# A change to a kernel

A Trainium2 kernel in Tile for eight cores. Each change is traced through the code before it is run; then its result is given, and at the end why.

## The reference

~~~python
import jax, jax.numpy as jnp
from jax import lax
import numpy as np
D_MODEL = 1024
BATCH = 1
SEQ = 1024
DEPTH = 1
N_META = 16
HEAD_DIM = 64
MIX_WIDTH = D_MODEL
W_A = MIX_WIDTH // 2
W_B = MIX_WIDTH - W_A
N_HEADS_A = W_A // HEAD_DIM
N_HEADS_B = W_B // HEAD_DIM
CONV_A_WIDTH = 3
CONV_B_WIDTH = 31
IN_PROJ_WIDTH = 3 * W_A + 2 * W_B
D_FF = ((8 * D_MODEL // 3 + 255) // 256) * 256
RMS_EPS = 1e-6
LN_EPS = 1e-5
kernel_name = "hybrid_shortconv_conformer_block"
def rms_norm(x, g):
    xf = x.astype(jnp.float32)
    y = xf * lax.rsqrt(jnp.mean(xf * xf, axis=-1, keepdims=True) + RMS_EPS)
    return (y * g.astype(jnp.float32)).astype(x.dtype)
def layer_norm(x, g, b):
    xf = x.astype(jnp.float32)
    mu = jnp.mean(xf, axis=-1, keepdims=True)
    var = jnp.mean(jnp.square(xf - mu), axis=-1, keepdims=True)
    y = (xf - mu) * lax.rsqrt(var + LN_EPS)
    return (y * g.astype(jnp.float32) + b.astype(jnp.float32)).astype(x.dtype)
def causal_depthwise_conv(u, w):
    k = w.shape[0]
    return lax.conv_general_dilated(
        u, w[:, None, :].astype(u.dtype),
        window_strides=(1,), padding=[(k - 1, 0)],
        dimension_numbers=("NWC", "WIO", "NWC"),
        feature_group_count=u.shape[-1])
def mixer(xn, w_in, conv_a_w, conv_b_w, conv_b_bias, ln_b_gain, ln_b_bias, w_out):
    h = jnp.einsum("btd,de->bte", xn, w_in)
    b_gate, c_gate, h_a, glu_val, glu_gate = jnp.split(
        h, [W_A, 2 * W_A, 3 * W_A, 3 * W_A + W_B], axis=-1)
    y_a = b_gate * causal_depthwise_conv(c_gate * h_a, conv_a_w)
    g = glu_val * jax.nn.sigmoid(glu_gate)
    z = causal_depthwise_conv(g, conv_b_w) + conv_b_bias.astype(g.dtype)
    y_b = jax.nn.silu(layer_norm(z, ln_b_gain, ln_b_bias))
    y = jnp.concatenate([y_a, y_b], axis=-1)
    return jnp.einsum("bte,ed->btd", y, w_out)
def swiglu(xn, w_gate, w_up, w_down):
    a = jnp.einsum("btd,df->btf", xn, w_gate)
    u = jnp.einsum("btd,df->btf", xn, w_up)
    return jnp.einsum("btf,fd->btd", jax.nn.silu(a) * u, w_down)
def setup_float32(seed: int = 0) -> dict:
    key = jax.random.key(0)
    ks = jax.random.split(key, 20)
    f32 = jnp.float32
    def nrm(k, shape, scale):
        return jax.random.normal(k, shape, f32) * scale
    def gain(k, n):
        return jnp.ones((DEPTH, n), f32) + 0.05 * jax.random.normal(k, (DEPTH, n), f32)
    return {
        "x": jax.random.normal(ks[0], (BATCH, SEQ, D_MODEL), f32),
        "meta_tokens": nrm(ks[1], (N_META, D_MODEL), 1.0),
        "pre_mix_norm": gain(ks[2], D_MODEL),
        "w_in": nrm(ks[3], (DEPTH, D_MODEL, IN_PROJ_WIDTH), D_MODEL ** -0.5),
        "conv_a_w": nrm(ks[4], (DEPTH, CONV_A_WIDTH, W_A), CONV_A_WIDTH ** -0.5),
        "conv_b_w": nrm(ks[5], (DEPTH, CONV_B_WIDTH, W_B), CONV_B_WIDTH ** -0.5),
        "conv_b_bias": nrm(ks[6], (DEPTH, W_B), 0.02),
        "ln_b_gain": gain(ks[7], W_B),
        "ln_b_bias": nrm(ks[8], (DEPTH, W_B), 0.02),
        "w_out": nrm(ks[9], (DEPTH, MIX_WIDTH, D_MODEL), MIX_WIDTH ** -0.5),
        "post_mix_norm": gain(ks[10], D_MODEL),
        "pre_ffn_norm": gain(ks[11], D_MODEL),
        "w_gate": nrm(ks[12], (DEPTH, D_MODEL, D_FF), D_MODEL ** -0.5),
        "w_up": nrm(ks[13], (DEPTH, D_MODEL, D_FF), D_MODEL ** -0.5),
        "w_down": nrm(ks[14], (DEPTH, D_FF, D_MODEL), D_FF ** -0.5),
        "post_ffn_norm": gain(ks[15], D_MODEL),
    }
def reference_float32(x, meta_tokens, pre_mix_norm, w_in, conv_a_w, conv_b_w, conv_b_bias,
              ln_b_gain, ln_b_bias, w_out, post_mix_norm, pre_ffn_norm,
              w_gate, w_up, w_down, post_ffn_norm):
    b = x.shape[0]
    meta = jnp.broadcast_to(meta_tokens[None].astype(x.dtype), (b, N_META, x.shape[-1]))
    h = jnp.concatenate([meta, x], axis=1)
    for l in range(DEPTH):
        mix = mixer(rms_norm(h, pre_mix_norm[l]), w_in[l], conv_a_w[l], conv_b_w[l],
                    conv_b_bias[l], ln_b_gain[l], ln_b_bias[l], w_out[l])
        h = h + rms_norm(mix, post_mix_norm[l])
        ff = swiglu(rms_norm(h, pre_ffn_norm[l]), w_gate[l], w_up[l], w_down[l])
        h = h + rms_norm(ff, post_ffn_norm[l])
    return h[:, N_META:, :]
_drawn_inputs = setup_float32
def setup_float32(seed=0):
    import zlib
    import numpy as np
    out = dict(_drawn_inputs(seed))
    spreads = {}
    factors = {'conv_b_bias': 3.372, 'ln_b_bias': 6.503}
    for name, (base, spread) in spreads.items():
        noise = np.random.default_rng([zlib.crc32(name.encode()), seed]).standard_normal(out[name].shape)
        drawn = base * np.exp(spread * noise) if base else spread * noise
        out[name] = __import__('jax').numpy.asarray(drawn.astype(out[name].dtype))
    for name, factor in factors.items():
        out[name] = (out[name] * factor).astype(out[name].dtype)
    return out
def setup_inputs():
    return {k: jnp.asarray(v).astype(jnp.bfloat16) for k, v in setup_float32(0).items()}
def reference(**inputs):
    out = reference_float32(**{k: v.astype(jnp.float32) for k, v in inputs.items()})
    return jax.tree.map(lambda v: v.astype(jnp.bfloat16), out)
~~~

## The kernel

This version passes the check below.

~~~python
import ml_dtypes
import numpy as np
import concourse.bass as bass
from concourse import mybir
from concourse.libnrt import logical_to_physical_core_id
from concourse.replica_groups import get_dma_mask_from_physical
BF = mybir.dt.bfloat16
F32 = mybir.dt.float32
I32 = mybir.dt.int32
ACT = mybir.ActivationFunctionType
ALU = mybir.AluOpType
POOL = mybir.EngineType.Pool
SP = mybir.EngineType.SP
ACTE = mybir.EngineType.Activation
D = 1024
TOK = 128
HALO = 32
NT = TOK + HALO
DFF = 1408
KT = D // 128
FT = DFF // 128
RMS_EPS = 1e-6
LN_EPS = 1e-5
ARMS = 256
def input_shard_spec():
    return {
        "w_gate": (None, None, "hbm"),
        "w_up": (None, None, "hbm"),
        "w_down": (None, "hbm", None),
    }
def core_of(arm, rank):
    logical = arm.logical - arm.logical % 8 + rank
    me = int(arm) % 128
    phys = logical_to_physical_core_id(logical, arm.node_id_4)
    return phys % 8, get_dma_mask_from_physical(me, phys)
def constants():
    p = np.arange(128)[:, None]
    ident = (p == np.arange(128)[None]).astype(np.float32)
    ident2 = (p % 64 == np.arange(64)[None]).astype(np.float32)
    blk = (p // 64 == np.arange(128)[None] // 64) / 512.0
    sel = np.zeros((128, 2, 33), np.float32)
    for pi in range(2):
        for m in range(32):
            k = 30 - (m - pi)
            if 0 <= k <= 30:
                sel[k, pi, m] = 0.5
        sel[31, pi, 32] = 1.0
    hal = np.zeros((128, 32), np.float32)
    for t in range(32):
        hal[t, t] = 1.0
    for t in range(16):
        hal[32 + t, 16 + t] = 1.0
    return np.concatenate([ident, ident2, blk, sel.reshape(128, 66), hal], axis=1).astype(ml_dtypes.bfloat16)
def kernel(tc, ins, outs):
    nc = tc.nc
    V, S, G, T = nc.vector, nc.scalar, nc.gpsimd, nc.tensor
    with (
        tc.manual_schedule(),
        tc.sbuf_pool(name="const", bufs=1) as cp,
        tc.sbuf_pool(name="wts", bufs=1) as wp,
        tc.sbuf_pool(name="act", bufs=1) as ap,
        tc.sbuf_pool(name="work", bufs=3) as kp,
        tc.sbuf_pool(name="tiny", bufs=4) as tp,
        tc.psum_pool(name="psum", bufs=8) as pp,
    ):
        def psum(shape, dt=F32):
            return pp.tile(shape, dt, tag="ps", name="ps")
        const_t = nc.inline_tensor(constants(), name="const_bf")
        masks = np.ones((8, 48), np.float32)
        masks[0, :32] = 0.0
        masks[1:, 32:] = 0.0
        mask_t = nc.inline_tensor(masks, name="halo_masks")
        cst = cp.tile([128, 418], BF, name="cst")
        ident, ident2, blk = cst[:, 0:128], cst[:, 128:192], cst[:, 192:320]
        sel = cst[0:32, 320:386].rearrange("k (a m) -> k a m", a=2)
        hal = cst[0:48, 386:418]
        cmb = cp.tile([128, 256], F32, name="cmb")
        w_in = wp.tile([128, 5, KT, 512], BF, name="w_in", tag="early")
        w_in_src = ins["w_in"][0].rearrange("(k p) (s e) -> p s k e", p=128, s=5)
        w_out = wp.tile([128, KT, D], BF, name="w_out")
        w_out_src = ins["w_out"][0].rearrange("(k p) d -> p k d", p=128)
        w_g = wp.tile([128, KT, DFF], BF, name="w_g")
        w_u = wp.tile([128, KT, DFF], BF, name="w_u")
        gsrc = ins["w_gate"][0].rearrange("(k p) f -> p k f", p=128)
        usrc = ins["w_up"][0].rearrange("(k p) f -> p k f", p=128)
        xt = ap.tile([128, D], BF, name="xt")
        xhm = ap.tile([48, D], BF, name="xhm")
        msk = cp.tile([48, 1], F32, name="msk")
        x2 = ins["x"][0]
        for arm in tc.SwitchCoreId([SP], n=ARMS):
            r = arm.logical % 8
            nc.sync.dma_start(out=xt[:], in_=x2[r * TOK:(r + 1) * TOK, :])
        for arm in tc.SwitchCoreId([ACTE], n=ARMS):
            r = arm.logical % 8
            h = (r * TOK + (D - HALO)) % D
            S.dma_start(out=xhm[0:HALO, :], in_=x2[h:h + HALO, :])
            S.dma_start(out=msk[:], in_=mask_t[r:r + 1, :].rearrange("o p -> p o"))
        S.dma_start(out=cst[:], in_=const_t[:, :])
        S.dma_start(out=xhm[HALO:48, :], in_=ins["meta_tokens"][:, :])
        hg = [ap.tile([128, 512], BF, name=f"hg{o}") for o in range(2)]
        wbn = cp.tile([32, 512], BF, name="wbn")
        prm = cp.tile([5, 512], BF, name="prm")
        gns = cp.tile([8, 128], BF, name="gns")
        G.dma_start(out=gns[:], in_=ins["pre_mix_norm"][0].rearrange("(k p) -> k p", p=128))
        gpm, gpr = [cp.tile([128, 512], BF, name=nm) for nm in ("gpm", "gpr")]
        for t, nm in ((gpm, "post_mix_norm"), (gpr, "pre_ffn_norm")):
            V.memset(t[:], 0.0)
            for h in range(2):
                G.dma_start(out=t[h * 64:(h + 1) * 64:32, :],
                            in_=ins[nm][0:1, h * 512:(h + 1) * 512].broadcast_to([2, 512]))
        G.dma_start(out=wbn[0:31, :], in_=ins["conv_b_w"][0])
        G.dma_start(out=wbn[31:32, :], in_=ins["conv_b_bias"][0:1, :])
        G.dma_start(out=prm[0:3, :], in_=ins["conv_a_w"][0])
        G.dma_start(out=prm[3:4, :], in_=ins["ln_b_gain"][0:1, :])
        G.dma_start(out=prm[4:5, :], in_=ins["ln_b_bias"][0:1, :])
        for lo, hi in ((0, 2), (2, 4), (4, 8)):
            nc.sync.dma_start(out=w_in[:, 4, lo:hi], in_=w_in_src[:, 4, lo:hi])
        for s in (3, 1, 2, 0):
            for c in (slice(0, 256), slice(256, 512)):
                nc.sync.dma_start(out=w_in[:, s, :, c], in_=w_in_src[:, s, :, c])
        def halves(name, src, parts=2):
            t = cp.tile([128, D // parts], BF, name=name)
            for h in range(parts):
                n = 128 // parts
                nc.sync.dma_start(
                    out=t[h * n:(h + 1) * n, :],
                    in_=src[0:1, h * (D // parts):(h + 1) * (D // parts)].broadcast_to([n, D // parts]))
            return t
        for lo, hi in ((0, 4), (4, 6), (6, 8)):
            nc.sync.dma_start(out=w_out[:, lo:hi], in_=w_out_src[:, lo:hi])
        def ffn_loads(*cols):
            for lo, hi in cols:
                for w, src in ((w_g, gsrc), (w_u, usrc)):
                    for k in range(0, KT, 2):
                        nc.sync.dma_start(out=w[:, k:k + 2, lo:hi], in_=src[:, k:k + 2, lo:hi])
        ffn_loads((0, 256), (256, 512))
        ones = cp.tile([128, 128], BF, name="ones")
        V.memset(ones[:], 1.0)
        eps = cp.tile([128, 2], F32, name="eps")
        V.memset(eps[:, 0:1], RMS_EPS)
        V.memset(eps[:, 1:2], LN_EPS)
        mhalf = cp.tile([128, 1], F32, name="mhalf")
        V.memset(mhalf[:], -0.5)
        ss0 = cp.tile([128, 4], F32, name="ss0")
        V.memset(ss0[:], 1.0)
        junk_a = cp.tile([128, 8], F32, name="junk_a")
        tables = []
        def act_table(fn):
            tables.append(fn)
            S.activation(junk_a[:, len(tables) - 1:len(tables)], eps[:, 0:1], fn)
        act_table(ACT.Sqrt)
        def keep_warm(n):
            warm = psum([128, 128])
            for _ in range(n):
                T.matmul(warm[:], ones[:], ones[:], start=True, stop=True)
        keep_warm(32)
        xn = ap.tile([128, D], BF, name="xn")
        junk1 = kp.tile([128, D], BF, tag="junk", name="junk", bufs=1)
        S.activation(junk1[:, 0:512], xt[:, 0:512], ACT.Square, accum_out=ss0[:, 0:1])
        V.scalar_tensor_tensor(out=xn[:, 0:512], in0=xt[:, 512:1024], scalar=1.0, in1=xt[:, 512:1024],
                               op0=ALU.mult, op1=ALU.mult, accum_out=ss0[:, 1:2])
        V.tensor_scalar(out=ss0[:, 2:3], in0=ss0[:, 1:2], scalar1=1.0 / D, scalar2=RMS_EPS,
                        op0=ALU.mult, op1=ALU.add)
        rt0 = cp.tile([128, 2], F32, name="rt0")
        rs0 = cp.tile([128, 2], F32, name="rs0")
        gcol_ps = psum([128, 8])
        T.matmul(gcol_ps[:], gns[:], ident[0:8, 0:8], start=True, stop=True)
        keep_warm(8)
        gcol = cp.tile([128, 8], F32, name="gcol")
        S.activation(rt0[:, 0:1], ss0[:, 0:1], ACT.Sqrt, scale=1.0 / D, bias=ss0[:, 2:3])
        V.reciprocal(rs0[:, 0:1], rt0[:, 0:1])
        xhn = ap.tile([48, D], BF, name="xhn")
        for h in range(2):
            cs_ = slice(h * 512, (h + 1) * 512)
            V.tensor_scalar(out=xn[:, cs_], in0=xt[:, cs_], scalar1=rs0[:, 0:1], scalar2=None, op0=ALU.mult)
        V.tensor_copy(out=gcol[:], in_=gcol_ps[:])
        junk1 = kp.tile([128, D], BF, tag="junk", name="junk", bufs=1)
        S.activation(junk1[0:48, :], xhm[:], ACT.Square, accum_out=ss0[0:48, 3:4])
        S.activation(rt0[0:48, 1:2], ss0[0:48, 3:4], ACT.Sqrt, scale=1.0 / D, bias=eps[0:48, 0:1])
        xT = ap.tile([128, KT, NT], BF, name="xT")
        tp0, tp1, tph = psum([128, 4, 128]), psum([128, 4, 128]), psum([128, KT, HALO])
        for k in range(KT):
            T.matmul((tp1 if k % 2 else tp0)[:, k // 2, :], xn[:, k * 128:(k + 1) * 128], ident,
                     start=True, stop=True)
        V.tensor_tensor(out=xT[:, 0:4:2, HALO:], in0=tp0[:, 0:2],
                        in1=gcol[:, 0:4:2].unsqueeze(2).broadcast_to([128, 2, 128]), op=ALU.mult)
        for k in (1, 3, 5, 7):
            S.activation(xT[:, k, HALO:], tp1[:, k // 2, :], ACT.Copy, scale=gcol[:, k:k + 1])
        V.tensor_tensor(out=xT[:, 4:8:2, HALO:], in0=tp0[:, 2:4],
                        in1=gcol[:, 4:8:2].unsqueeze(2).broadcast_to([128, 2, 128]), op=ALU.mult)
        V.reciprocal(rs0[0:48, 1:2], rt0[0:48, 1:2])
        V.tensor_scalar(out=xhn[:], in0=xhm[:], scalar1=rs0[0:48, 1:2], scalar2=msk[:],
                        op0=ALU.mult, op1=ALU.mult)
        for t in (gpm, gpr):
            V.stream_shuffle(t[:].bitcast(F32), t[:].bitcast(F32), [0] * 32)
        tap = psum([128, 8, 33])
        def halo_T():
            for k in range(KT):
                T.matmul(tph[:, k, :], xhn[:, k * 128:(k + 1) * 128], hal, start=True, stop=True)
            V.tensor_tensor(out=xT[:, :, 0:HALO], in0=tph[:], in1=gcol[:].unsqueeze(2).broadcast_to([128, KT, HALO]),
                            op=ALU.mult)
        toe = wp.tile([128, 8, 16, 2, 64], BF, name="toe", tag="toe")
        def build_toe(g, eng):
            eng.tensor_tensor(
                out=toe[:, g].rearrange("p j o (c d) -> p (j o) c d", d=2),
                in0=wt2[:, g].unsqueeze(2).broadcast_to([128, 32, 32, 2]),
                in1=ident2.rearrange("p (c d) -> p c d", d=2).unsqueeze(1).broadcast_to([128, 32, 32, 2]),
                op=ALU.mult,
            )
        def in_proj(sec, g, off):
            ps = psum([128, NT])
            for k in range(KT):
                T.matmul(ps[:, off:], w_in[:, sec, k, g * 128:(g + 1) * 128], xT[:, k, off:],
                         start=(k == 0), stop=(k == KT - 1))
            return ps
        gg = ap.tile([128, 8, NT // 2], BF, name="gg")
        gates = [psum([128, NT]) for _ in range(4)]
        def gate(k, c):
            for g in range(4):
                T.matmul(gates[g][:, c], w_in[:, 4, k, g * 128:(g + 1) * 128], xT[:, k, c],
                         start=(k == 0), stop=(k == KT - 1))
        wt2 = cp.tile([128, 8, 32, 2], BF, name="wt2")
        zbias = cp.tile([128, 8], F32, name="zbias")
        def taps():
            for pi in range(2):
                for g in range(8):
                    T.matmul(tap[pi * 64:(pi + 1) * 64, g, :], wbn[:, g * 64:(g + 1) * 64], sel[:, pi, :],
                             start=True, stop=True)
            S.copy(out=wt2[:], in_=tap[:, :, 0:32].unsqueeze(3).broadcast_to([128, 8, 32, 2]))
            S.copy(out=zbias[:].unsqueeze(2), in_=tap[:, :, 32:33])
            act_table(ACT.Tanh)
        for k in range(KT):
            gate(k, slice(HALO, NT))
            if k == 2:
                taps()
            if k == 5:
                halo_T()
        for k in range(KT):
            gate(k, slice(0, HALO))
        build_toe(6, G)
        build_toe(7, G)
        for h in range(2):
            G.tensor_copy(out=cmb[:, h * 64:(h + 1) * 64], in_=ident2)
        for a in range(4):
            r = slice(a * 32, (a + 1) * 32)
            G.tensor_copy(out=cmb[r, 128:256].rearrange("p (b c) -> p b c", b=4),
                          in_=ident[r, r].unsqueeze(1).broadcast_to([32, 4, 32]))
        xr = [ap.tile([128, 512], BF, name=f"xr{o}") for o in range(2)]
        xg = [ap.tile([128, 512], F32, name=f"xg{o}") for o in range(2)]
        gmr = ap.tile([128, 512], F32, name="gmr")
        for o in range(2):
            for h in range(2):
                G.tensor_copy(out=xr[o][h * 64:(h + 1) * 64, :],
                              in_=xt[o * 64:(o + 1) * 64, h * 512:(h + 1) * 512])
        G.tensor_mul(gmr[:], gpm[:], gpr[:])
        G.tensor_mul(xg[0][:], xr[0][:], gpr[:])
        th = []
        for g in range(4):
            t = ap.tile([128, NT], BF, name=f"th{g}")
            S.activation(t[:], gates[g][:], ACT.Tanh, scale=0.5)
            th.append(t)
        act_table(ACT.Sqrt)
        def glu_b(g):
            ps = in_proj(3, g, 0)
            for hh in range(2):
                rows = slice(hh * 64, (hh + 1) * 64)
                for p in range(2):
                    V.scalar_tensor_tensor(
                        out=gg[p * 64:(p + 1) * 64, 2 * g + hh, :],
                        in0=th[g][rows, p::2], scalar=1.0, in1=ps[rows, p::2],
                        op0=ALU.add, op1=ALU.mult)
        build_toe(0, V)
        build_toe(1, V)
        build_toe(2, V)
        glu_b(0)
        glu_b(1)
        build_toe(3, V)
        glu_b(2)
        glu_b(3)
        build_toe(4, V)
        cs = []
        A0 = HALO - 2
        for g in range(4):
            pc = in_proj(1, g, A0)
            t = ap.tile([128, NT], BF, name=f"cs{g}")
            S.copy(out=t[:, A0:], in_=pc[:, A0:])
            cs.append(t)
        pps = psum([128, 4, 5])
        for g in range(4):
            T.matmul(pps[:, g, :], prm[:, g * 128:(g + 1) * 128], ident[0:5, 0:5], start=True, stop=True)
        pcol = cp.tile([128, 4, 5], F32, name="pcol")
        S.copy(out=pcol[:], in_=pps[:])
        z = ap.tile([128, 8, 64], BF, name="z")
        zq = ap.tile([128, 8, 64], BF, name="zq")
        NB = HALO // 2
        def conv(q):
            for g in ((0, 1, 2, 3) if q == 0 else (6, 7, 4, 5)):
                pz = psum([128, 64])
                for j in range(16):
                    T.matmul(pz[:], toe[:, g, j].rearrange("p o c -> p (o c)"),
                             gg[:, g, NB - j:NB - j + 64], start=(j == 0), stop=(j == 15))
                S.activation(z[:, g, :], pz[:], ACT.Identity, bias=zbias[:, g:g + 1])
        conv(0)
        build_toe(5, V)
        S.activation(zq[:, 0:4], z[:, 0:4], ACT.Square)
        ya = [ap.tile([128, TOK], F32, name=f"ca{g}") for g in range(4)]
        for gp in (0, 2):
            us = []
            for g in (gp, gp + 1):
                ph = in_proj(2, g, A0)
                u = kp.tile([128, NT], BF, tag="u", name="u")
                V.tensor_mul(u[:, A0:], cs[g][:, A0:], ph[:, A0:])
                us.append(u)
            for g, u in zip((gp, gp + 1), us):
                S.activation(ya[g][:], u[:, A0:NT - 2], ACT.Copy, scale=pcol[:, g, 0:1])
            for j in (1, 2):
                for g, u in zip((gp, gp + 1), us):
                    V.scalar_tensor_tensor(out=ya[g][:], in0=u[:, A0 + j:NT - 2 + j], scalar=pcol[:, g, j:j + 1],
                                           in1=ya[g][:], op0=ALU.mult, op1=ALU.add)
        conv(1)
        S.activation(zq[:, 4:8], z[:, 4:8], ACT.Square)
        pst = psum([128, 2, 64])
        def stats(lo, hi):
            for g in range(lo, hi):
                T.matmul(pst[:, 0, :], blk, z[:, g, :], start=(g == 0), stop=(g == 7))
        def stats2(lo, hi):
            for g in range(lo, hi):
                T.matmul(pst2[:], blk, zq[:, g, :], start=(g == 0), stop=(g == 7))
        pst2 = psum([128, 64])
        yT = ap.tile([128, 8, TOK], BF, name="yT")
        pbs = []
        def b_proj(g):
            pb = psum([128, TOK])
            for k in range(KT):
                T.matmul(pb[:], w_in[:, 0, k, g * 128:(g + 1) * 128], xT[:, k, HALO:],
                         start=(k == 0), stop=(k == KT - 1))
            bs = kp.tile([128, TOK], BF, tag="bs", name="bs", bufs=4)
            return pb, bs
        def b_evac(g, pb, bs, eng):
            if eng is S:
                S.copy(out=bs[:], in_=pb[:])
            else:
                V.tensor_copy(out=bs[:], in_=pb[:])
            G.tensor_mul(yT[:, g, :], ya[g][:], bs[:])
        mu = pst[:, 0, :]
        m2 = ap.tile([128, 64], F32, name="m2")
        zc = ap.tile([128, 8, 64], F32, name="zc")
        var = ap.tile([128, 64], F32, name="var")
        sd = ap.tile([128, 64], F32, name="sd")
        rs = ap.tile([128, 64], F32, name="rs")
        zn = ap.tile([128, 8, 64], BF, name="zn")
        stats(0, 4)
        stats2(0, 4)
        b_evac(0, *b_proj(0), S)
        stats(4, 8)
        stats2(4, 8)
        S.activation(m2[:], mu, ACT.Square)
        V.tensor_sub(var[:], pst2[:], m2[:])
        V.tensor_scalar(out=var[:], in0=var[:], scalar1=0.0, scalar2=None, op0=ALU.max)
        V.tensor_sub(zc[:], z[:], mu.unsqueeze(1).broadcast_to([128, 8, 64]))
        b_evac(1, *b_proj(1), S)
        S.activation(sd[:], var[:], ACT.Sqrt, bias=eps[:, 1:2])
        act_table(ACT.Silu)
        V.reciprocal(rs[:], sd[:])
        b_evac(2, *b_proj(2), V)
        pb3 = b_proj(3)
        for gp in range(2):
            g4 = slice(gp * 4, (gp + 1) * 4)
            V.tensor_mul(zn[:, g4, :], zc[:, g4, :], rs[:].unsqueeze(1).broadcast_to([128, 4, 64]))
            if gp == 0:
                b_evac(3, *pb3, V)
        def shuffle(gp):
            zs = psum([128, 2, 2, 64])
            for p in range(2):
                for hh in range(2):
                    T.matmul(zs[hh * 64:(hh + 1) * 64, :, p, :], ident[:, p * 64:(p + 1) * 64],
                             zn[:, gp * 4 + hh:(gp + 1) * 4:2, :], start=True, stop=True)
            for j in range(2):
                g = gp * 2 + j
                S.activation(yT[:, 4 + g, :].rearrange("c (t p) -> c t p", p=2),
                             zs[:, j].rearrange("c p t -> c t p"), ACT.Silu,
                             scale=pcol[:, g, 3:4], bias=pcol[:, g, 4:5])
        late = wp.tile([128, 5 * KT * 512], BF, name="late", tag="early")
        w_d = late[:, 0:FT * D].rearrange("p (i d) -> p i d", i=FT)
        aT = late[:, FT * D:FT * (D + 256)].rearrange("p (i t) -> p i t", i=FT)
        rest = late[:, FT * (D + 256):FT * (D + 256) + 6144]
        hres = [rest[:, o * 1024:(o + 1) * 1024].bitcast(F32) for o in range(2)]
        mixr = [rest[:, 2048 + o * 1024:3072 + o * 1024].bitcast(F32) for o in range(2)]
        mixg = [rest[:, 4096 + o * 512:4608 + o * 512] for o in range(2)]
        mixs = [rest[:, 5120 + o * 512:5632 + o * 512] for o in range(2)]
        dsrc = ins["w_down"][0].rearrange("(k p) d -> p k d", p=128)
        HTo = ap.tile([128, 2, 4, 2, 64], BF, name="HTo")
        HTp = ap.tile([128, 2, 4, 2, 64], BF, name="HTp")
        rp0 = ap.tile([128, 512], BF, name="rp0")
        rpq = [ap.tile([128, 256], BF, name=f"rpq{o}") for o in range(2)]
        got = wp.tile([128, 4, 8, 256], BF, name="got", tag="toe")
        got0 = got[:, 0:2].rearrange("p a r c -> p (a r c)").rearrange("p (r c) -> p r c", r=8)
        gotq = [got[:, 2], got[:, 3]]
        r2c = ap.tile([128, 2], F32, name="r2c")
        r2p = ap.tile([128, 2], F32, name="r2p")
        shared = [HTp, r2p, rp0, *rpq, got]
        with tc.collective(replica_groups=[list(range(8))], shared_outs=[t[:] for t in shared], sems=10) as cc:
            own, reads = cc.sems[9], []
            def to_pair(dst, src, sem):
                reads.append(src)
                for arm in tc.SwitchCoreId([POOL], n=ARMS):
                    pnc, mask = core_of(arm, (arm.logical % 8) ^ 1)
                    cc.remote_dma(dst, src, remote_sem=sem, pid=pnc, routing_id=arm.pa.rid, dma_engine_mask=mask,
                                  local_sem=own)
                cc.wait_inc(sem, 16, acquire=[dst])
            def out_proj(ps, o, ks):
                for k in ks:
                    for h in range(2):
                        T.matmul(ps[h * 64:(h + 1) * 64, :], yT[:, k, o * 64:(o + 1) * 64],
                                 w_out[:, k, h * 512:(h + 1) * 512], start=(k == 0), stop=(k == KT - 1))
            def tiny(nm):
                return tp.tile([128, 1], F32, tag=nm, name=nm, bufs=4)
            def sumsq(src, n=512):
                junk = kp.tile([128, D], BF, tag="junk", name="junk", bufs=1)
                ss = tiny("ss")
                S.activation(junk[:, :n], src, ACT.Square, accum_out=ss[:])
                return ss
            def combine(ss, four=False):
                pt = psum([128, 1])
                T.matmul(pt[:], cmb[:, 128:256] if four else cmb[:, 0:128], ss[:], start=True, stop=True)
                return pt
            def inv_root(pt):
                rt = tiny("rt")
                S.activation(rt[:], pt[:], ACT.Sqrt, scale=1.0 / D, bias=eps[:, 0:1])
                r = tiny("r")
                V.reciprocal(r[:], rt[:])
                return r
            mix = [psum([128, 512]) for o in range(2)]
            V.memset(mixr[0][0:1, 0:1], 0.0)
            def mean_sq(ss, ms=None):
                pt = combine(ss)
                ms = tiny("ms") if ms is None else ms
                V.tensor_scalar(out=ms[:], in0=pt[:], scalar1=1.0 / D, scalar2=RMS_EPS, op0=ALU.mult, op1=ALU.add)
                return ms
            halfc = [slice(0, 256), slice(256, 512)]
            r1 = [tiny("r1") for _ in range(2)]
            def post_norm(o, ss):
                V.tensor_mul(mixr[o][:, halfc[0]], mix[o][:, halfc[0]], gmr[:, halfc[0]])
                ms = mean_sq(ss)
                V.tensor_mul(mixr[o][:, halfc[1]], mix[o][:, halfc[1]], gmr[:, halfc[1]])
                G.tensor_tensor(out=r1[o][:], in0=ms[:], in1=mhalf[:], op=ALU.pow)
                if o == 0:
                    G.tensor_mul(xg[1][:], xr[1][:], gpr[:])
                for c in halfc:
                    V.scalar_tensor_tensor(out=hg[o][:, c], in0=mixr[o][:, c], scalar=r1[o][:], in1=xg[o][:, c],
                                           op0=ALU.mult, op1=ALU.add)
            def transposed(o, hc):
                ps = psum([128, 2, 2, 64])
                for kk in range(2):
                    c = (hc * 2 + kk) * 128
                    T.matmul(ps[:, kk].rearrange("p h t -> p (h t)"), hg[o][:, c:c + 128], ident,
                             start=True, stop=True)
                S.copy(out=HTo[:, o, hc * 2:hc * 2 + 2], in_=ps[:])
            def send_half(o):
                to_pair(HTp[:, o], HTo[:, o], cc.sems[o])
            out_proj(mix[0], 0, [0])
            out_proj(mix[1], 1, [0])
            shuffle(0)
            out_proj(mix[0], 0, [1, 2])
            shuffle(1)
            out_proj(mix[0], 0, [3, 4])
            out_proj(mix[1], 1, [1])
            out_proj(mix[0], 0, [5, 6, 7])
            ss = sumsq(mix[0][:])
            out_proj(mix[1], 1, [2, 3, 4])
            post_norm(0, ss)
            out_proj(mix[1], 1, [5, 6, 7])
            ss = sumsq(mix[1][:])
            transposed(0, 0)
            post_norm(1, ss)
            transposed(0, 1)
            send_half(0)
            def gate_up(i, ps, H, o=None, js=(0, 1)):
                cols = slice(i * 128, (i + 1) * 128)
                base = 128 * (H is HTp)
                for j in js:
                    w = (w_g, w_u)[j]
                    for k in (0, 1, 4, 5, 2, 3, 6, 7):
                        if o is None:
                            rhs, dst = H[:, :, k % 4, k // 4, :], ps[:, j, base:base + 128]
                        else:
                            rhs, dst = H[:, o, k % 4, k // 4, :], ps[:, j, base + o * 64:base + (o + 1) * 64]
                        T.matmul(dst, w[:, k, cols], rhs, start=(k == 0), stop=(k == 7))
            r2b = ap.tile([128, 256], F32, name="r2b")
            aus = {}
            def glu_a(i, ps):
                t = kp.tile([128, 2, 256], F32, tag="au", name="au", bufs=3)
                V.tensor_mul(t[:], ps[:], r2b[:].unsqueeze(1).broadcast_to([128, 2, 256]))
                sg = kp.tile([128, 256], BF, tag="sg", name="sg")
                S.activation(sg[:], t[:, 0, :], ACT.Silu)
                aus[i] = (sg, t)
            def glu_b2(i):
                sg, t = aus.pop(i)
                V.tensor_mul(aT[:, i, :], sg[:], t[:, 1, :])
            def glu(i, ps):
                glu_a(i, ps)
                if i:
                    glu_b2(i - 1)
            def row_of(col):
                w = kp.tile([128, 128], F32, tag="bc", name="bc", bufs=2)
                V.tensor_scalar(out=w[:], in0=ones[:], scalar1=col, scalar2=0.5, op0=ALU.mult, op1=ALU.mult)
                return w
            def spread(w, dst):
                T.matmul(dst, w[:], cmb[:, 0:64], start=True, stop=True)
            EARLY = 4
            early = [psum([128, 2, 256]) for _ in range(EARLY)]
            gate_up(0, early[0], HTo, 0)
            gate_up(1, early[1], HTo, 0)
            for o in range(2):
                S.copy(out=mixs[o], in_=mix[o][:])
            gate_up(2, early[2], HTo, 0, [0])
            gate_up(3, early[3], HTo, 0, [0])
            transposed(1, 0)
            transposed(1, 1)
            send_half(1)
            G.memset(w_g[0:1, 0, 512:513], 0.0)
            ffn_loads((512, 768), (768, 1024), (1024, 1408))
            ssb = [None, None]
            for o in range(2):
                V.tensor_mul(mixg[o], mixs[o], gpm[:])
                V.scalar_tensor_tensor(out=hres[o], in0=mixg[o], scalar=r1[o][:], in1=xr[o][:],
                                       op0=ALU.mult, op1=ALU.add)
                ssb[o] = sumsq(hres[o])
            gate_up(0, early[0], HTo, 1)
            gate_up(1, early[1], HTo, 1)
            for o in (0, 1):
                gate_up(2, early[2], HTo, o, [1])
                gate_up(3, early[3], HTo, o, [1])
            for i in (2, 3):
                gate_up(i, early[i], HTo, 1, [0])
            ms2 = cp.tile([128, 2], F32, name="ms2")
            for o in range(2):
                mean_sq(ssb[o], ms2[:, o:o + 1])
            G.tensor_tensor(out=r2c[:], in0=ms2[:], in1=mhalf[:].broadcast_to([128, 2]), op=ALU.pow)
            gate_up(0, early[0], HTp, 0)
            gate_up(1, early[1], HTp, 0)
            to_pair(r2p[:], r2c[:], cc.sems[8])
            G.memset(w_d[0:1, 0, 0:1], 0.0)
            nc.sync.dma_start(out=w_d[:, 0:6], in_=dsrc[:, 0:6])
            nc.sync.dma_start(out=w_d[:, 6:11], in_=dsrc[:, 6:11])
            gpf = halves("gpf", ins["post_ffn_norm"])
            gpq = halves("gpq", ins["post_ffn_norm"], 4)
            gate_up(0, early[0], HTp, 1)
            gate_up(1, early[1], HTp, 1)
            gate_up(2, early[2], HTp)
            gate_up(3, early[3], HTp)
            rows_ps = psum([128, 256])
            spread(row_of(r2c[:, 0:1]), rows_ps[:, 0:64])
            spread(row_of(r2c[:, 1:2]), rows_ps[:, 64:128])
            spread(row_of(r2p[:, 0:1]), rows_ps[:, 128:192])
            spread(row_of(r2p[:, 1:2]), rows_ps[:, 192:256])
            S.copy(out=r2b[:], in_=rows_ps[:])
            for i in range(EARLY):
                glu(i, early[i])
            for i in range(EARLY, FT):
                ps = psum([128, 2, 256])
                gate_up(i, ps, HTo)
                gate_up(i, ps, HTp)
                glu(i, ps)
            glu_b2(FT - 1)
            act_table(ACT.Sqrt)
            hq = [ap.tile([128, 256], F32, name=f"hq{o}") for o in range(2)]
            for o in range(2):
                for q in range(4):
                    src = (q // 2) * 64 + o * 32
                    G.tensor_copy(out=hq[o][q * 32:(q + 1) * 32, :],
                                  in_=hres[1][src:src + 32, (q % 2) * 256:(q % 2 + 1) * 256])
            def down(t0, parts, extra=None, midway=None):
                n, w = 128 // parts, D // parts
                ps = psum([128, w])
                for i in range(FT):
                    for q in range(parts):
                        T.matmul(ps[q * n:(q + 1) * n, :], aT[:, i, t0:t0 + n], w_d[:, i, q * w:(q + 1) * w],
                                 start=(i == 0), stop=(i == FT - 1 and extra is None), tile_position=(0, q * n))
                    if i == 6 and midway is not None:
                        midway()
                if extra is not None:
                    for q in range(parts):
                        T.matmul(ps[q * n:(q + 1) * n, :], ident[:, q * n:(q + 1) * n], extra[:],
                                 start=False, stop=True, tile_position=(0, q * n))
                return ps
            def partial(ps, t0, dst, sem):
                part = ap.tile([128, ps.shape[-1]], BF, name=f"part{t0}")
                V.tensor_copy(out=part[:], in_=ps[:])
                to_pair(dst[:], part[:], sem)
                return part
            pid2 = nc.partition_id(engines=[mybir.EngineType.SP, mybir.EngineType.Activation])
            def norm_a(ps, g):
                w = g.shape[-1]
                ss = sumsq(ps[:], w)
                fg = kp.tile([128, 512], F32, tag="fg", name="fg", bufs=2)
                V.tensor_mul(fg[:, :w], ps[:], g[:])
                return ss, fg
            def norm_b(pt, fg, res, got, sem):
                w = res.shape[-1]
                r = inv_root(pt)
                fin = ap.tile([128, w], BF, name=f"fin{sem}")
                V.scalar_tensor_tensor(out=fin[:], in0=fg[:, :w], scalar=r[:], in1=res[:],
                                       op0=ALU.mult, op1=ALU.add)
                for arm in tc.SwitchCoreId([POOL], n=ARMS):
                    rank = arm.logical % 8
                    pnc, mask = core_of(arm, 0)
                    if rank == 0:
                        G.tensor_copy(out=got[:, 0, :], in_=fin[:])
                        cc.wait_inc(cc.sems[sem], 3 * 16 + 4 * 8, acquire=[got])
                    else:
                        cc.remote_dma(got[:, rank, :], fin[:], remote_sem=cc.sems[sem], pid=pnc,
                                      routing_id=arm.pa.rid, dma_engine_mask=mask, local_sem=own)
                return fin
            pts = {}
            partial(down(128, 2), 0, rp0, cc.sems[2])
            p0 = down(0, 2, rp0)
            ss, fg0 = norm_a(p0, gpf)
            def mid0():
                pts[0] = combine(ss)
            p = down(192, 4, None, mid0)
            fin0 = norm_b(pts[0], fg0, hres[0], got0, 5)
            part1 = partial(p, 64, rpq[0], cc.sems[3])
            part2 = partial(down(224, 4), 96, rpq[1], cc.sems[4])
            p1 = down(64, 4, rpq[0])
            ss, fg1 = norm_a(p1, gpq)
            def mid1():
                pts[1] = combine(ss, True)
            p2 = down(96, 4, rpq[1], mid1)
            fin1 = norm_b(pts[1], fg1, hq[0], gotq[0], 6)
            ss, fg2 = norm_a(p2, gpq)
            fin2 = norm_b(combine(ss, True), fg2, hq[1], gotq[1], 7)
            for arm in tc.SwitchCoreId([POOL], n=ARMS):
                n = 0 if arm.logical % 8 == 0 else bin(core_of(arm, 0)[1]).count("1")
                cc.wait_inc(own, len(reads) * 16 + 3 * n, block_collective=True,
                            acquire_for_writing=[*reads, *([f[:] for f in (fin0, fin1, fin2)] if n else [])])
        rows = outs[0][0].rearrange("(r t) d -> t r d", t=TOK)
        with tc.If(pid2 == 0):
            for h, eng in enumerate((nc.sync, S)):
                eng.dma_start(out=rows[0:64, :, h * 512:(h + 1) * 512], in_=got0[h * 64:(h + 1) * 64])
        for o in range(2):
            r0 = 64 + o * 32
            with tc.If(pid2 == 0):
                for q in range(4):
                    (S if q % 2 else nc.sync).dma_start(out=rows[r0:r0 + 32, :, q * 256:(q + 1) * 256],
                                                        in_=gotq[o][q * 32:(q + 1) * 32])
~~~

## The check

Each version is built for the chip and then run in the instruction-level simulator with its race detector on. The run must end, and the outputs must be finite and agree with the reference within bounds. A version can fail by a data race, a semaphore race, a deadlock, NaN or inf, wrong values, a read of memory that it has not written, or a refusal by the build. The simulator fills memory that was never written with NaN and refuses most reads of bytes that still belong to an earlier tile. Tile gives a tile its slot at its first write; tiles of one tag take their slots in the order in which the code first writes them, while other ready work may be reordered; a deadlock over slots is found when the kernel is built.

## Change 1, to the kernel above

~~~diff
--- before.py
+++ after.py
@@ -87,32 +87,43 @@
         xhm = ap.tile([48, D], BF, name="xhm")
         msk = cp.tile([48, 1], F32, name="msk")
         x2 = ins["x"][0]
+        ones = cp.tile([128, 128], BF, name="ones")
+        V.memset(ones[:], 1.0)
         for arm in tc.SwitchCoreId([SP], n=ARMS):
             r = arm.logical % 8
+            h = (r * TOK + (D - HALO)) % D
             nc.sync.dma_start(out=xt[:], in_=x2[r * TOK:(r + 1) * TOK, :])
+            nc.sync.dma_start(out=xhm[0:HALO, :], in_=x2[h:h + HALO, :])
+        eps = cp.tile([128, 2], F32, name="eps")
+        V.memset(eps[:, 0:1], RMS_EPS)
+        V.memset(eps[:, 1:2], LN_EPS)
+        junk_a = cp.tile([128, 8], F32, name="junk_a")
+        tables = []
+        def act_table(fn):
+            tables.append(fn)
+            S.activation(junk_a[:, len(tables) - 1:len(tables)], eps[:, 0:1], fn)
+        act_table(ACT.Sqrt)
+        S.dma_start(out=cst[:], in_=const_t[:, :])
         for arm in tc.SwitchCoreId([ACTE], n=ARMS):
             r = arm.logical % 8
-            h = (r * TOK + (D - HALO)) % D
-            S.dma_start(out=xhm[0:HALO, :], in_=x2[h:h + HALO, :])
             S.dma_start(out=msk[:], in_=mask_t[r:r + 1, :].rearrange("o p -> p o"))
-        S.dma_start(out=cst[:], in_=const_t[:, :])
-        S.dma_start(out=xhm[HALO:48, :], in_=ins["meta_tokens"][:, :])
         hg = [ap.tile([128, 512], BF, name=f"hg{o}") for o in range(2)]
         wbn = cp.tile([32, 512], BF, name="wbn")
         prm = cp.tile([5, 512], BF, name="prm")
         gns = cp.tile([8, 128], BF, name="gns")
+        G.dma_start(out=xhm[HALO:48, :], in_=ins["meta_tokens"][:, :])
         G.dma_start(out=gns[:], in_=ins["pre_mix_norm"][0].rearrange("(k p) -> k p", p=128))
+        G.dma_start(out=wbn[0:31, :], in_=ins["conv_b_w"][0])
+        G.dma_start(out=wbn[31:32, :], in_=ins["conv_b_bias"][0:1, :])
+        G.dma_start(out=prm[0:3, :], in_=ins["conv_a_w"][0])
+        G.dma_start(out=prm[3:4, :], in_=ins["ln_b_gain"][0:1, :])
+        G.dma_start(out=prm[4:5, :], in_=ins["ln_b_bias"][0:1, :])
         gpm, gpr = [cp.tile([128, 512], BF, name=nm) for nm in ("gpm", "gpr")]
         for t, nm in ((gpm, "post_mix_norm"), (gpr, "pre_ffn_norm")):
             V.memset(t[:], 0.0)
             for h in range(2):
                 G.dma_start(out=t[h * 64:(h + 1) * 64:32, :],
                             in_=ins[nm][0:1, h * 512:(h + 1) * 512].broadcast_to([2, 512]))
-        G.dma_start(out=wbn[0:31, :], in_=ins["conv_b_w"][0])
-        G.dma_start(out=wbn[31:32, :], in_=ins["conv_b_bias"][0:1, :])
-        G.dma_start(out=prm[0:3, :], in_=ins["conv_a_w"][0])
-        G.dma_start(out=prm[3:4, :], in_=ins["ln_b_gain"][0:1, :])
-        G.dma_start(out=prm[4:5, :], in_=ins["ln_b_bias"][0:1, :])
         for lo, hi in ((0, 2), (2, 4), (4, 8)):
             nc.sync.dma_start(out=w_in[:, 4, lo:hi], in_=w_in_src[:, 4, lo:hi])
         for s in (3, 1, 2, 0):
@@ -134,21 +145,10 @@
                     for k in range(0, KT, 2):
                         nc.sync.dma_start(out=w[:, k:k + 2, lo:hi], in_=src[:, k:k + 2, lo:hi])
         ffn_loads((0, 256), (256, 512))
-        ones = cp.tile([128, 128], BF, name="ones")
-        V.memset(ones[:], 1.0)
-        eps = cp.tile([128, 2], F32, name="eps")
-        V.memset(eps[:, 0:1], RMS_EPS)
-        V.memset(eps[:, 1:2], LN_EPS)
         mhalf = cp.tile([128, 1], F32, name="mhalf")
         V.memset(mhalf[:], -0.5)
         ss0 = cp.tile([128, 4], F32, name="ss0")
         V.memset(ss0[:], 1.0)
-        junk_a = cp.tile([128, 8], F32, name="junk_a")
-        tables = []
-        def act_table(fn):
-            tables.append(fn)
-            S.activation(junk_a[:, len(tables) - 1:len(tables)], eps[:, 0:1], fn)
-        act_table(ACT.Sqrt)
         def keep_warm(n):
             warm = psum([128, 128])
             for _ in range(n):
@@ -191,8 +191,6 @@
         V.reciprocal(rs0[0:48, 1:2], rt0[0:48, 1:2])
         V.tensor_scalar(out=xhn[:], in0=xhm[:], scalar1=rs0[0:48, 1:2], scalar2=msk[:],
                         op0=ALU.mult, op1=ALU.mult)
-        for t in (gpm, gpr):
-            V.stream_shuffle(t[:].bitcast(F32), t[:].bitcast(F32), [0] * 32)
         tap = psum([128, 8, 33])
         def halo_T():
             for k in range(KT):
@@ -301,6 +299,8 @@
                              gg[:, g, NB - j:NB - j + 64], start=(j == 0), stop=(j == 15))
                 S.activation(z[:, g, :], pz[:], ACT.Identity, bias=zbias[:, g:g + 1])
         conv(0)
+        for t in (gpm, gpr):
+            V.stream_shuffle(t[:].bitcast(F32), t[:].bitcast(F32), [0] * 32)
         build_toe(5, V)
         S.activation(zq[:, 0:4], z[:, 0:4], ACT.Square)
         ya = [ap.tile([128, TOK], F32, name=f"ca{g}") for g in range(4)]
~~~

### Trace

1. The hunks, in order.
 - `ones` and its memset move up, ahead of the SP arm.
 - The SP arm also loads `xhm[0:HALO]`, and `h` is computed there.
 - `eps`, `junk_a`, `act_table` and the first `act_table(ACT.Sqrt)` move ahead of `cst`'s load. The ACT arm keeps only `msk`.
 - The `meta_tokens` load into `xhm[32:48]` moves to G. The `wbn` and `prm` loads move ahead of `gpm`/`gpr` on G.
 - The old places of `ones`, `eps`, `junk_a` and `act_table` are removed.
 - The two `V.stream_shuffle` calls on `gpm` and `gpr` move from before `tap` to after `conv(0)`.

2. Are `ones` and `eps` written before their first read? `V.memset(ones[:], 1.0)` now comes first, and `keep_warm` reads it later. `eps[:, 0:1]` is written by `V.memset(eps[:, 0:1], RMS_EPS)` before `act_table` reads it. `junk_a` column 0 is a write only. These moves carry the same bytes in the same pool, so space is unchanged.

3. Is `xhm` whole? For rank 0, h = (0+992)%1024 = 992, giving rows 992..1023. For rank 3, h = (384+992)%1024 = 352, giving rows 352..383. For rank 7, h = 864, giving rows 864..895. All are in bounds and equal to the old values. Rows 32..47 come from G. The first reader, `S.activation(junk1[0:48, :], xhm[:], ...)`, comes after all these in the code, and Tile makes its waits on the DMA queues concerned. A plain copy without a cast is allowed on SP and on GpSimd. This closes.

4. `cst` and `msk` stay on S with an unchanged source. `cst` is first read by the `gcol_ps` matmul, later in the code. `wbn` rows 0..31 and `prm` rows 0..4 are filled by the same five DMAs, only earlier. This also closes.

5. The shuffle: what do `gpm` and `gpr` hold before it? `V.memset(t[:], 0.0)` clears all 128 rows. Then `out=t[h * 64:(h + 1) * 64:32, :]` fills rows 0, 32 for h=0 and rows 64, 96 for h=1. The other 124 rows are zero. The shuffle with mask `[0] * 32` copies row 0 of each 32-partition quadrant to the other 31 rows; it is what makes the gains present on every row.

6. Who reads these tiles between the old and the new place? After the gate loop stand `G.tensor_mul(gmr[:], gpm[:], gpr[:])` and `G.tensor_mul(xg[0][:], xr[0][:], gpr[:])`. Both come before `glu_b(0)`, the `cs` loop and `conv(0)`, so both now precede the shuffle in the code.

7. Could G run those multiplies after V's shuffle? Tile tracks dependencies in code order: the multiplies depend on the DMAs and the memset, and the shuffle becomes a write after their reads. The shuffle therefore waits for G. There is no race, and the order is fixed as multiply, then shuffle. All bytes read were written by memset or DMA, so no unwritten read arises either.

8. Values: `gmr` row 0 is the true product, row 1 is 0·0 = 0, row 31 is 0, row 32 is true, row 127 is 0. `xg[0]` row 1 = xr·0 = 0. Neither tile is written again. `xg[1]` is made in `post_norm(0, ss)`, after the shuffle, and is right.

9. Follow to the result. `mixr[0] = mix*gmr` is zero on 124 rows. `hg[0] = mixr*r1 + xg[0]` is zero there, so of the 64 tokens of o=0 only tokens 0 and 32 keep a value in both halves. `hg[1]` keeps only `xg[1]` on 62 tokens and loses the mixer term. The transposes pass this to `HTo[:, 0]`, and `send_half(0)` sends it to the pair core. The gate and up products of 62 tokens are then 0, silu(0)·0 = 0, and `down` gives 0.

10. Does that become NaN? `r2c` is taken from `hres`, which uses the later `mixg = mixs*gpm` with shuffled `gpm`, so it is ordinary. In `inv_root` the sum of squares is 0, but the bias `eps[:, 0:1]` = 1e-6 makes the root 1e-3 and the reciprocal finite; 0·1000 = 0. The output for those tokens is `hres` alone. The reference adds `rms_norm(ff, post_ffn_norm)`, of RMS about 1 per element, so nearly half of all tokens lack a term of order one.

11. The moved shuffle at its new place is the same instruction on the same operands, between `glu_b`'s V work and `build_toe(5, V)`. Its wait on G is met: those two multiplies need `xr`, `gpm` and `gpr`, none of which wait for anything later in V's queue. No cycle forms. The collective's counts and semaphores are untouched.

12. Forecast: startup moves close, and no race, hang or NaN is found. The one certain fault, on every schedule, is that `gmr` and `xg[0]` are built from gains not yet spread over the partitions, giving finite but largely wrong outputs.

Verdict before the run: it gives wrong values (chance of passing: 2 in 100).

### Result

The version gave wrong values.

~~~text
AssertionError: relative error 5.695858e-01 > 2e-2
assert 0.5695858271753043 < 0.02
~~~

## Trying a fix

Step 6, with the values in steps 8 and 9: `gmr` and `xg[0]` read `gpm` and `gpr` before the moved shuffle. The resulting error is 0.5695858 against the limit 2e-2. The shuffle must precede both multiplies; directly before them it still stays behind `halo_T`.

~~~diff
--- before.py
+++ after.py
@@ -251,4 +251,6 @@
                 G.tensor_copy(out=xr[o][h * 64:(h + 1) * 64, :],
                               in_=xt[o * 64:(o + 1) * 64, h * 512:(h + 1) * 512])
+        for t in (gpm, gpr):
+            V.stream_shuffle(t[:].bitcast(F32), t[:].bitcast(F32), [0] * 32)
         G.tensor_mul(gmr[:], gpm[:], gpr[:])
         G.tensor_mul(xg[0][:], xr[0][:], gpr[:])
@@ -300,6 +302,4 @@
                 S.activation(z[:, g, :], pz[:], ACT.Identity, bias=zbias[:, g:g + 1])
         conv(0)
-        for t in (gpm, gpr):
-            V.stream_shuffle(t[:].bitcast(F32), t[:].bitcast(F32), [0] * 32)
         build_toe(5, V)
         S.activation(zq[:, 0:4], z[:, 0:4], ACT.Square)
~~~

Both multiplies now read spread gains on all 128 rows, as do the later `xg[1]` and `mixg`. V waits at the shuffle only for gain loads issued early on G, and G then waits for V, so no cycle forms. Tile space and semaphore counts stay the same. What remains is a second fault in the startup moves that the wrong values hid, which steps 2 to 4 make unlikely. Chance of passing: 94 in 100.

The patched version passed the check.

The pass confirms that spreading the gains ahead of both multiplies removes the wrong values; it does not prove each startup move alone, and the patched version was not run on a chip. The patch cures the fault. It gives up the shuffle's place after `conv(0)` but keeps it out of the startup path, behind `halo_T`. The two multiplies could instead be moved behind the shuffle, ahead of `post_norm`.

## Why change 1 failed

The deciding rule is that Tile takes dependencies in code order: a read sees the last write ahead of it there. In the kernel before the change, both multiplies stood after the shuffle, and that place alone protected them. A chip would be harmed too, since the order that Tile enforces is itself the wrong one.

The trace in hindsight. The forecast was right. Steps 5 and 6 decided it: 4 rows filled, 124 zero, and both `G.tensor_mul` calls ahead of the moved shuffle. Step 8 holds: `xg[1]` is made in `post_norm`, after the shuffle. Step 9's 62 tokens recount: only tokens 0 and 32 have gains in both halves. Step 10's nearly half is 62 × 8 = 496 of 1024. The result bears out step 10's finding that the outputs stay finite, and step 7's that order, not a race, is at fault. The patched version kept the startup moves and passed, which agrees with steps 2 to 4.

To carry over. When an in-place step that completes a tile (here a shuffle spreading one row over a quadrant) moves later, list every read of that tile between the old and the new place, on all engines, because zeros left by a memset raise no error about unwritten memory.
